# A change to a kernel

A Trainium2 kernel in raw Bass. Each change is traced through the code before it is run; then its result is given, and at the end why.

## The inputs

From the reference program:

~~~python
D_MODEL = 1024
BATCH = 1
SEQ = 256
DEPTH = 1
CHUNK = 64
Q_BLOCK = 128
SB_HEADS = 8
SB_HEAD_DIM = D_MODEL // SB_HEADS
SB_WIDTH = SB_HEADS * SB_HEAD_DIM
RET_HEADS = 4
RET_KEY_DIM = D_MODEL // RET_HEADS
RET_VAL_DIM = D_MODEL // RET_HEADS
RET_QK_WIDTH = RET_HEADS * RET_KEY_DIM
RET_WIDTH = RET_HEADS * RET_VAL_DIM
ROPE_BASE = 10000.0
EPS = 1e-6
SPLIT_SIZES = (SB_WIDTH, SB_WIDTH, SB_WIDTH, SB_WIDTH,
               RET_QK_WIDTH, RET_QK_WIDTH, RET_WIDTH, RET_WIDTH,
               D_MODEL, D_MODEL)
IN_COLS = sum(SPLIT_SIZES)
SPLIT_POINTS = tuple(int(v) for v in np.cumsum(SPLIT_SIZES)[:-1])
MLA_HEADS = 8
QK_NOPE = 64
QK_ROPE = 32
QK_HEAD = QK_NOPE + QK_ROPE
V_HEAD = 64
Q_LORA = 256
KV_LORA = 128
ROPE_THETA = 10000.0
RWKV_HEADS = 8
RWKV_HEAD = 64
RWKV_DIM = RWKV_HEADS * RWKV_HEAD
DECAY_LORA = 64
AAA_LORA = 64
GATE_LORA = 128
GN_EPS = 64e-5
PEER_HEADS = 8
N_KEYS = 128
N_EXPERTS = N_KEYS * N_KEYS
D_KEY = 256
HALF_KEY = D_KEY // 2
TOPK = 16
def setup_inputs(seed=0):
    out = dict(first_inputs(seed))
    for name, value in second_inputs(seed + 1).items():
        if name != "x":
            out[name + "_2"] = value
    return out
def setup_inputs(seed=0):
    import zlib
    import numpy as np
    out = dict(_drawn_inputs(seed))
    spreads = {}
    factors = {'b_merge': 8.0,
     'sb_q_gain': 8.0,
     'sb_k_gain': 8.0,
     'ret_out_gain': 3.529,
     'norm_mix_2': 5.083,
     'q_a_norm_2': 64.0,
     'w_uq_2': 17.644,
     'kv_a_norm_2': 64.0,
     'q_norm_2': 64.0,
     'k_norm_2': 64.0,
     'w_decay_up_2': 64.0,
     'w_aaa_up_2': 3.545,
     'aaa_base_2': 5.002,
     'k_k_2': 64.0,
     'k_a_2': 7.525,
     'r_k_2': 4.091,
     'ln_x_w_2': 64.0,
     'ln_x_b_2': 200.0,
     'norm_ffn_2': 39.168,
     'w_ukv_2': 5.022,
     'w_o_mla_2': 4.987,
     'decay_base_2': 8.0,
     'w_query_2': 8.0,
     'sub_keys1_2': 8.0,
     'sub_keys2_2': 8.0,
     'expert_down_2': 8.0,
     'expert_up_2': 8.0}
    for name, (base, spread) in spreads.items():
        noise = np.random.default_rng([zlib.crc32(name.encode()), seed]).standard_normal(out[name].shape)
        drawn = base * np.exp(spread * noise) if base else spread * noise
        out[name] = __import__('jax').numpy.asarray(drawn.astype(out[name].dtype))
    for name, factor in factors.items():
        out[name] = (out[name] * factor).astype(out[name].dtype)
    return out
~~~

## The kernel

This version passes the check below. Parts that the changes do not touch are left out, as marked.

~~~python
from contextlib import ExitStack
import numpy as np
import concourse.bass as bass
from concourse import mybir
from concourse.alu_op_type import AluOpType as ALU
F32 = mybir.dt.float32
I32 = mybir.dt.int32
U32 = mybir.dt.uint32
F32R = mybir.dt.float32r
ACT = mybir.ActivationFunctionType
AX = mybir.AxisListType.X
P = 128
S = 256
TT = S // P
D = 1024
KT = D // P
CW = 512
EPS = 1e-6
SB_H, SB_D = 8, 128
RET_H, RET_D, CHUNK = 4, 256, 64
# ... lines 21 to 23 left out
RD = RH * RN
# ... lines 25 to 29 left out
Q_, K_, V_, G_, RQ, RK, RV, RG, M1, M2 = range(10)
# ... lines 31 to 71 left out
    at, where = 0, {}
# ... lines 73 to 78 left out
        self.used, self.at = [0] * 8, {}
    def use(self, key, b):
        assert key not in self.at, key
        self.at[key] = (b, self.used[b])
        self.used[b] += 1
        return self.at[key]
class Own:
    def __init__(self, eng, sem):
        self.eng, self.sem, self.n = eng, sem, 0
    def settle(self, instruction):
        instruction.then_inc(self.sem, 1)
        self.n += 1
        self.eng.wait_ge(self.sem, self.n)
# ... lines 92 to 94 left out
def program(nc, ctx, I, out):
    pe, v, a, g, sp = nc.tensor, nc.vector, nc.scalar, nc.gpsimd, nc.sync
    def sem(name):
        return ctx.enter_context(nc.semaphore(name))
# ... lines 99 to 101 left out
    v_own, a_own, g_own = Own(v, sem("vector_own")), Own(a, sem("scalar_own")), Own(g, sem("pool_own"))
    tokens_in = [sem("tokens0_in"), sem("tokens1_in")]
# ... lines 104 to 110 stand in the diff
    ada_at = {x: p for p, x in enumerate((1, 3, 5, 7, 11, 13, 14, 16, 18, 19, 21, 24, 26, 28, 29, 31))}
    EARLY, PIECES = len(ada_at), 24
# ... lines 113 to 116 left out
    mod_at = [g * D + h * CW for g in (0, 1, 3, 4, 2, 5) for h in range(2)]
    ada_load = {ada_x[p] + 5: p + 2 for p in range(EARLY - 2)}
    ada_b_load = {row_x[r] + 6: r + 2 for r in range(EARLY // 2 - 2)}
    SPLIT = 26
# ... lines 121 to 125 left out
    h_rounded, h_split, turn_high = sem("h_rounded"), sem("h_split"), sem("turn_high")
# ... lines 127 to 131 left out
    ret_rooted, ret_done, mod_ready, merged_half = sem("ret_rooted"), sem("ret_done"), sem("mod_ready"), sem("merged_half")
    x_half, x_added, aside_free = sem("x_half"), sem("x_added"), sem("aside_free")
# ... lines 134 to 164 left out
    def fill(key, b):
        b, n = psum.use(key, b)
        if n:
            pe.wait_ge(free[b], n)
        return bank[b]
    def filled(key):
        return full[psum.at[key][0]]
    def emptied(key):
        return free[psum.at[key][0]]
    def held(eng, key):
        b, n = psum.at[key]
        eng.wait_ge(full[b], n + 1)
        return bank[b]
    def clear(eng, key):
        b, n = psum.at[key]
        eng.wait_ge(free[b], n + 1)
    side_next, block_next = [0], [0]
    def side(key):
        side_next[0] += 1
        return fill(key, 4 + (side_next[0] - 1) % 4)
    ident = carve("ident", P)
    hT_at = cursor[0]
    hT = carve("hT", KT, S)
    hT_flat = hT.rearrange("p k n -> p (k n)")
    slot_at = cursor[0]
    slot = [carve(f"slot{j}", KT * CW) for j in range(2)]
# ... lines 191 to 196 left out
    X = carve("X", TT, D)
    gt = carve("gt", D)
# ... lines 199 to 202 left out
        at, n = where[name]
        return src[:, at:at + n]
    w_in, w_in2, w_ada, mod_dram = I["w_in"][0], I["w_in_2"][0], I["w_ada_2"][0], I["mod_dram"]
    chunks = [(("in", c), w_in, c * CW, CW) for c in range(20)]
    for name, w in (("sb", "w_branch_sb"), ("ret", "w_branch_ret"), ("out", "w_out")):
        chunks += [((name, c), I[w][0], c * CW, CW) for c in range(2)]
    chunks += [(("mla",), w_in2, 0, MLA_IN)]
    chunks += [(("rw", j), w_in2, MLA_IN + j * CW, CW if j < 3 else 256) for j in range(4)]
    chunks += [(("gate", j), w_in2, GATES + j * CW, CW) for j in range(4)]
    chunks += [(("o_mla",), I["w_o_mla_2"][0], 0, D), (("o_rwkv",), I["w_o_rwkv_2"][0], 0, D)]
    chunks += [(("out2", c), I["w_out_2"][0], c * CW, CW) for c in range(2)]
# ... lines 214 to 219 stand in the diff
        if h % 2:
            held(eng, (*chunks[h // 2][0], 0, 1))
        else:
            eng.wait_ge(half_done, h // 2 + 1)
# ... lines 224 to 230 stand in the diff
        return x[:, at:at + n].unsqueeze(2).broadcast_to([P, n, P])
    P1 = carve("P1", TT, 10, D)
    P1c = P1.rearrange("p t g d -> p t (g d)")
# ... lines 234 to 241 left out
    h_hi = carve("h_hi", KT, S)
    w_hi = [carve(f"w_hi{j}", KT // 2, CW) for j in range(3)]
# ... lines 244 to 249 stand in the diff
    sb_e = [carve(f"sb_e{j}", 3 * P) for j in range(2)]
    sb_p = [carve(f"sb_p{j}", 3 * P) for j in range(2)]
# ... lines 252 to 258 left out
    oa_hi, oa_lo = carve("oa_hi", KT, S), carve("oa_lo", KT, S)
# ... lines 260 to 266 left out
    h_lo = carve("h_lo", KT, S)
    ret_gain, bmerge = P1[:, 0, Q_, :], P1[:, :, K_, :]
    sb_sq = P1[:, :, RV:RG + 1, :]
    sb_sums = stat[:, 0:32].rearrange("p (t g h) -> p t g h", t=TT, g=2)
    merged1, aside1 = P1[:, :, Q_, :], P1[:, :, K_, :]
    ret_o, ret_sq = P1[:, :, RQ, :], P1[:, :, RK, :]
    ret_s = stat[:, 32:40].rearrange("p (t h) -> p t h", t=TT)
    cursor[0] = persistent_top
    P2 = carve("P2", TT, w_in2.shape[1])
# ... lines 276 to 286 left out
    w_gate = carve("w_gate", RD)
# ... lines 288 to 380 left out
    for j, at in enumerate((4 * 4 * D, 5 * 4 * D, 0, 4 * D)):
        cursor[0] = lasting_top + at
        up_hi[j] = carve(f"up_high{j}", D)
# ... lines 384 to 391 left out
    peer_tmp = carve("peer_tmp", TT, D)
# ... lines 393 to 400 left out
    rank_u, rank = carve("rank_u", 2, TP, TOPK, dt=U32), carve("rank", 2, TP, TOPK)
    key_of, sel_key = carve("key_of", 2, TP, TOPK), carve("sel_key", 2, TP, TOPK)
# ... lines 403 to 414 stand in the diff
            b = fill((tag, t, k // 4), 4 + 2 * t + k // 4)
# ... lines 416 to 426 stand in the diff
    def pe_three(o, lhs, lhs_high, rhs, rhs_high, start, stop):
        pe.matmul(o, lhsT=lhs_high.bitcast(F32R), rhs=rhs_high.bitcast(F32R), start=start, stop=False,
# ... lines 429 to 431 left out
        return pe.matmul(o, lhsT=lhs.bitcast(F32R), rhs=rhs_high.bitcast(F32R), start=False, stop=stop,
                         skip_group_check=True)
    def pe_halves(name, hi, lo, t, halves):
        i = chunk_at[name]
        key = (*name, 0, t)
        if key not in psum.at:
            b = block_next[0]
            block_next[0] = (b + 1) % 4
            fill(key, b)
        sums = bank[psum.at[key][0]]
        for half in halves:
            h = 2 * i + half
            pe.wait_ge(w_low_made, h)
            for k in range(KT // 2):
                at = (slice(None), half * KT // 2 + k, slice(t * P, (t + 1) * P))
                m = pe_three(sums, lo[at], hi[at], w_low[h % 4][:, k, :], w_hi[w_high_at[h]][:, k, :],
                             half == 0 and k == 0, half == 1 and k == KT // 2 - 1)
            if half:
# ... lines 450 to 462 stand in the diff
        for t in range(TT):
            b = block_next[0]
            block_next[0] = (b + 1) % 4
            sums = fill(("in", 0, 0, t), b)
# ... lines 467 to 472 left out
    def pe_ada_row(r, b):
        row = fill(("ada", r), b)[0:1, :]
# ... lines 475 to 480 left out
    def pe_sb_turn(i, j):
        b = fill(("sbT", i, j), 4 + j)
        pe.wait_ge(sb_normed, 2 * i + j + 1)
        for qk in range(2):
            for t in range(TT):
                m = pe.transpose(b[:, (2 * qk + t) * P:(2 * qk + t + 1) * P], sb_n[j][:, t, qk, :], ident)
        m.then_inc(filled(("sbT", i, j)), 1)
    def pe_sb_score(i, j):
        z, q, k = fill(("sbz", i, j), 6 + j), sb_T[j][:, 0, :], sb_T[j][:, 1, :]
# ... lines 490 to 528 left out
    def pe_first_block():
# ... lines 530 to 533 left out
        for x in range(40):
# ... lines 535 to 546 left out
            if x == 39:
                for j in range(2):
                    clear(pe, ("sbo", 3, j))
                pe_turn("oaT", tiles_of(P1[:, :, G_, :]))
            if x == 0:
                pe_first_half()
            else:
                for t in range(TT):
                    if x == 1:
                        pe.wait_ge(h_split, 2 * t + 2)
                    pe_halves(("in", x // 2), h_hi, h_lo, t, (x % 2,))
            if x in row_at:
                pe_ada_row(row_at[x], 4 + row_at[x] % 2)
    def pe_merge():
        b = side(("modT",))
        pe.wait_ge(mod_in, 64)
        pe.transpose(b[:, 0:48], mod_rows[0:48, :], ident[0:48, 0:48]).then_inc(filled(("modT",)), 1)
        for c in range(2):
            for t in range(TT):
# ... lines 566 to 585 stand in the diff
        pe_halves(("out", 0), oa_hi, oa_lo, 1, (0, 1))
        pe_features("h2", P2[:, :, 0:D], 2, 0)
        pe_halves(("out", 1), oa_hi, oa_lo, 1, (0, 1))
    def pe_mla_turn(i, j):
        b = fill(("mlaT", i, j), 4 + j)
        pe.wait_ge(mla_staged, 4 * i + j + 1)
        for qk in range(2):
            for t in range(TT):
                m = pe.transpose(b[0:QH, (2 * qk + t) * P:(2 * qk + t + 1) * P], mla_i[j][:, t, qk, :], ident)
        m.then_inc(filled(("mlaT", i, j)), 1)
    def pe_mla_score(i, j):
        z, T = fill(("mlaz", i, j), 4 + j), mla_T[j][0:QH].rearrange("p a n -> p (a n)")
# ... lines 598 to 600 left out
    def pe_mla_keys(i, j):
        b = fill(("mlak", i, j), 4 + j)
        pe.wait_ge(mla_exp, 2 * (4 * i + j) + 2)
        for k in range(3):
            m = pe.transpose(b[:, k * P:(k + 1) * P], mla_w[j][:, k * P:(k + 1) * P], ident)
        m.then_inc(filled(("mlak", i, j)), 1)
    def pe_mla_weigh(i, j):
        o, w = fill(("mlao", i, j), 4 + j), mla_s[j]
        x = [KVm[:, t, (4 * i + j) * P + NOPE:(4 * i + j) * P + NOPE + VH] for t in range(TT)]
        pe.matmul(o[:, 0:VH], lhsT=w[:, 0:P], rhs=x[0], start=True, stop=True)
        pe.matmul(o[:, VH:2 * VH], lhsT=w[:, P:2 * P], rhs=x[0], start=True, stop=False)
        pe.matmul(o[:, VH:2 * VH], lhsT=w[:, 2 * P:], rhs=x[1], start=False, stop=True).then_inc(filled(("mlao", i, j)), 1)
# ... lines 613 to 620 stand in the diff
        pe.wait_ge(lat_normed, 4)
        pe_turn("latT", tiles_of(lat), size=3)
        for t in range(TT):
# ... lines 624 to 630 stand in the diff
                pe_sums(("uq", half, t), latT, w_uq[:, :, half * n:(half + 1) * n], t)
        for half in range(2):
            for t in range(TT):
                pe_sums(("ukv", half, t), latT[:, 2:3, :], w_ukv[:, :, half * CW:(half + 1) * CW], t)
        for j in (2, 3):
            for t in range(TT):
                pe_block(("rw", j), hT, t)
        for i in range(2):
            for q, step in enumerate((None, pe_mla_turn, pe_mla_score, pe_mla_keys)):
# ... lines 640 to 644 left out
                pe_block(("gate", 2 * i + q // 2), hT, q % 2)
# ... lines 646 to 649 left out
        pe_turn("omT", tiles_of(om))
    def pe_rwkv():
        for j, n in ((3, 256), (1, CW), (0, CW), (2, CW)):
            for t in range(TT):
                clear(pe, ("rw", j, 0, t))
                b = side(("shift", j, t))
                at = slice(MLA_IN + j * CW, MLA_IN + j * CW + n)
                m = pe.matmul(b[:, 0:n], lhsT=shift, rhs=P2[:, t, at], start=True, stop=(t == 0))
                if t == 1:
                    m = pe.matmul(b[:, 0:n], lhsT=carry, rhs=P2[:, 0, at], start=False, stop=True)
# ... lines 660 to 662 left out
        for t in range(TT):
# ... lines 664 to 666 left out
            pe.transpose(b[:, 2 * P:3 * P], x[:, 2 * 64:], ident).then_inc(filled(("ldT", t)), 1)
# ... lines 668 to 812 left out
    def pe_mix():
        for k in range(2):
            clear(pe, ("omT", k))
        for part in range(2):
# ... lines 817 to 822 left out
        for part in range(2):
            for t in range(TT):
                pe_block(("o_rwkv",), yT, t, part, 2)
        pe.wait_ge(merged_half, 8)
        pe_turn("m2T", tiles_of(merged2))
        for k in range(4):
            clear(pe, ("m2T", k))
        pe_block(("out2", 0), hT, 0)
        pe_block(("out2", 1), hT, 0)
        pe_block(("out2", 0), hT, 1)
        pe_features("h3", peer_tmp, 4, 0)
        pe_block(("out2", 1), hT, 1)
    def pe_query():
# ... lines 836 to 838 left out
        pe_features("h3", peer_tmp, 4, 1)
        b = fill(("keysT",), 4)
        pe.wait_ge(peer_in, 64)
        for k in range(2):
            m = pe.transpose(b[:, k * P:(k + 1) * P], keys[:, k, :], ident)
# ... lines 844 to 853 left out
    def pe_query_half(c, half):
        name = ("query", c)
# ... lines 856 to 862 stand in the diff
                block_next[0] = (b + 1) % 4
                fill((*name, 0, t), b)
            sums = bank[psum.at[(*name, 0, t)][0]].rearrange("p (a n) -> p a n", a=2)
            for k2 in range(2):
                for k in range(KT):
                    m = pe.matmul(sums[:, k2, tok], lhsT=w[:, k, (2 * t + k2) * P:(2 * t + k2 + 1) * P], rhs=hT[:, k, tok],
# ... lines 869 to 871 left out
        chunk_end[name] = (*name, 0, 1)
# ... lines 873 to 883 left out
    def pe_tile_turn(n):
        pe.wait_ge(down_in[n % 3], 16 * (n // 3 + 1))
        for k4 in range(2):
            b = fill(("turn", n, k4), turn_banks[n % 3][k4])
            for k in range(4):
                m = pe.transpose(b[:, k * P:(k + 1) * P], down_tile[n % 3][:, (4 * k4 + k) * P:(4 * k4 + k + 1) * P], ident)
            m.then_inc(filled(("turn", n, k4)), 1)
    def pe_tile_down(n):
        b = fill(("down", n), 6 + n % 2)[:, 0:S]
# ... lines 893 to 928 left out
    def v_turn(tag, dst, n, size=4):
# ... lines 930 to 935 left out
    def v_rstd(dst, sums, count):
        v.wait_ge(count[0], count[1])
# ... lines 938 to 955 left out
    def v_ada_sum(p):
# ... lines 957 to 966 left out
        elif r > 1:
# ... lines 968 to 990 left out
    def v_split(h):
# ... lines 992 to 1001 stand in the diff
        m = v.tensor_reduce(sb_sums[:, t], sb_sq[:, t].rearrange("p g (h d) -> p g h d", h=SB_H), AX, ALU.add)
# ... lines 1003 to 1008 left out
    def v_sb_norm(i, j):
# ... lines 1010 to 1012 left out
        v.tensor_tensor(sb_n[j], P1[:, :, Q_:K_ + 1, h * SB_D:(h + 1) * SB_D],
# ... lines 1014 to 1028 left out
    def v_sb_weigh(i, j):
        o = held(v, ("sbo", i, j))
        x = P1[:, :, G_, (2 * i + j) * SB_D:(2 * i + j + 1) * SB_D]
        v.tensor_tensor(x, o[:, 0:2 * P].rearrange("p (t d) -> p t d", t=TT), x, ALU.mult).then_inc(emptied(("sbo", i, j)), 1)
    def v_ret_rotate(i, j):
# ... lines 1034 to 1036 left out
        lo, hi = (P1[:, :, RQ:RK + 1, (2 * i + j) * RET_D + h * P:(2 * i + j) * RET_D + (h + 1) * P] for h in range(2))
# ... lines 1038 to 1060 left out
    def v_first_block():
# ... lines 1062 to 1070 left out
        for t in range(TT):
            for k in range(2):
                v.wait_ge(h_rounded, 2 * t + k + 1)
                at = (slice(None), slice(4 * k, 4 * k + 4), slice(t * P, (t + 1) * P))
                v_low(h_lo[at], h_raw[t][:, 4 * k:4 * k + 4, :], h_hi[at]).then_inc(h_split, 1)
# ... lines 1076 to 1119 left out
    def v_gated(name, part, t, gate, to, merged, aside, count):
        at = slice(part * CW, (part + 1) * CW)
        key = name
        if t == 0:
            b = held(v, key)
            m = v.tensor_tensor(to[:, t, at], b, gate(t, at), ALU.mult)
            m.then_inc(emptied(key), 1)
            clear(v, key)
        else:
            clear(v, key)
            m = v.tensor_tensor(to[:, t, at], aside[:, t, at], gate(t, at), ALU.mult)
            if merged is not None:
                v_own.settle(m)
        if merged is not None:
            v.tensor_tensor(merged[:, t, at], merged[:, t, at], aside[:, t, at], ALU.add).then_inc(merged_half, 1)
        elif t == 1:
            m.then_inc(count, 1)
    def v_merge():
# ... lines 1138 to 1151 left out
        for t in range(TT):
            o = ret_o[:, t].rearrange("p (h d) -> p h d", h=RET_H)
            m = v.tensor_tensor(o, o, ret_s[:, t].unsqueeze(2).broadcast_to([P, RET_H, RET_D]), ALU.mult)
        v_own.settle(m)
        v.tensor_tensor(ret_o, ret_o, P1[:, :, RG, :], ALU.mult).then_inc(ret_done, 1)
        v_split(44)
        v.wait_ge(merge_gated, 2)
# ... lines 1159 to 1180 stand in the diff
            b = held(v, ("out", c, 0, 0))
            v.tensor_tensor(X[:, 0, at], X[:, 0, at], b, ALU.add).then_inc(emptied(("out", c, 0, 0)), 1)
        clear(v, ("out", 1, 0, 0))
        v_norm(P2[:, :, 0:D], 2, 0)
        clear(v, ("out", 0, 0, 1))
        v.tensor_tensor(X[:, 1, 0:CW], X[:, 1, 0:CW], aside1[:, 1, 0:CW], ALU.add).then_inc(x_added, 1)
        v_features("h2", modT[:, 4, :], modT[:, 0, :], 0)
        clear(v, ("out", 1, 0, 1))
# ... lines 1189 to 1195 stand in the diff
            v_rstd(r, r, (lat_rooted, j + 1))
        for t in range(TT):
            for j, (c0, n, x) in enumerate(((0, Q_LORA, qa_gain), (Q_LORA, KV_LORA, kva_gain))):
                v.scalar_tensor_tensor(lat[:, t, c0:c0 + n], P2[:, t, c0:c0 + n], stat[:, 48 + 2 * j + t:49 + 2 * j + t],
                                       x, ALU.mult, ALU.mult).then_inc(lat_normed, 1)
            v.scalar_tensor_tensor(kpe[:, t, 0, :], P2[:, t, Q_LORA + KV_LORA:MLA_IN], stat[:, 52 + t:53 + t],
# ... lines 1202 to 1223 left out
    def v_rope(dst, x, heads):
        R = ROPE // 2
        p, q, c = ropet[0][:, :, 0:heads, :], ropet[1][:, :, 0:heads, :], rope_c[:, :, 0:heads, :]
        lo, hi = x[:, :, :, 0:R], x[:, :, :, R:]
# ... lines 1228 to 1252 left out
        for t, at in enumerate((slice(0, P), slice(P, 3 * P))):
# ... lines 1254 to 1265 left out
    def v_mla():
# ... lines 1267 to 1294 left out
        for dst, src, f, x, n, at in ((qh, Qv, 0, q_gain[:, 0:NOPE], NOPE, 0), (qh, Qv, 1, q_gain[:, NOPE:], ROPE, NOPE),
                                      (kh, KVv, 2, k_gain[:, 0:NOPE], NOPE, 0)):
# ... lines 1297 to 1307 left out
        v_take(("rw", 2, 0, 0), P2[:, 0, MLA_IN + 2 * CW:MLA_IN + 3 * CW])
        v_take(("rw", 3, 0, 0), P2[:, 0, MLA_IN + 3 * CW:MLA_IN + 3 * CW + 256])
        for i in range(2):
            for q, step in enumerate((v_mla_stage, v_mla_turn, v_mla_score, v_mla_keys)):
# ... lines 1312 to 1319 left out
                if q % 2 == 0:
                    c = 2 * i + q // 2
                    v_take(("gate", c, 0, 0), P2[:, 0, GATES + c * CW:GATES + (c + 1) * CW])
# ... lines 1323 to 1327 left out
    def v_rwkv():
        for j in range(4):
# ... lines 1330 to 1336 stand in the diff
                v.tensor_tensor(RW[:, t, j * CW:j * CW + n], b[:, 0:n], mu[:, j * CW:j * CW + n],
                                ALU.mult).then_inc(emptied(("shift", j, t)), 1)
# ... lines 1339 to 1464 left out
        for part in range(2):
            for t in range(TT):
                v_gated(("o_mla", part, t), part, t, lambda t, at: gate2(0, t, at), merged2, None, aside2, aside_free)
        for part in range(2):
# ... lines 1469 to 1487 left out
    def v_query():
# ... lines 1489 to 1493 left out
        v_high(hT_high, hT).then_inc(h_high_ready, 1)
# ... lines 1495 to 1573 left out
    def v_choose():
# ... lines 1575 to 1577 left out
        for part in range(5):
            v_picks(0, part)
        held(v, ("query", 3, 0, 1))
        v_low(hT_low, hT, hT_high).then_inc(h_low_ready, 1)
# ... lines 1582 to 1630 left out
    def a_load(dst, src, count):
        a.dma_start(dst, src, allow_slow_non_contiguous=True).then_inc(count, 16)
    def a_take(key, dst):
        b = held(a, key)
        a.copy(dst, b[:, 0:dst.shape[1]]).then_inc(emptied(key), 1)
    def a_turn(tag, dst, n, size=4):
# ... lines 1637 to 1640 left out
    def a_root(dst, sums, n, eps_col, count):
        a.activation(dst, sums, ACT.Sqrt, bias=col[:, eps_col:eps_col + 1], scale=1.0 / n).then_inc(count, 1)
# ... lines 1643 to 1663 left out
    def a_sb_squares():
# ... lines 1665 to 1667 left out
        for t in range(TT):
            a.activation(sb_sq[:, t], P1[:, t, Q_:K_ + 1, :], ACT.Square).then_inc(sb_squared, 1)
    def a_mod_loads():
        for j in range(2):
            a.wait_ge(mod_out[j], 16 * EARLY // 4)
        for n, (at, g) in enumerate(((0, 0), (16, 3))):
            a_load(mod_rows[at:at + 16, :], mod_dram[0, g * D:(g + 2) * D].rearrange("(r p) -> r p", p=P), mod_in)
        a_load(mod_rows[32:40, :], I["norm_mix_2"][0].rearrange("(r p) -> r p", p=P), mod_in)
        a_load(mod_rows[40:48, :], I["norm_ffn_2"][0].rearrange("(r p) -> r p", p=P), mod_in)
# ... lines 1677 to 1692 left out
    def a_ret_weigh(i, j):
        o = held(a, ("reto", i, j))
        h = 2 * i + j
        a.copy(P1[:, :, RQ, h * RET_D:(h + 1) * RET_D], o.rearrange("p (t d) -> p t d", t=TT)
               ).then_inc(emptied(("reto", i, j)), 1)
    def a_split(h):
        a.wait_ge(half_in[h % 4], 16 * (h // 4 + 1))
        used = [g for g in range(1, h) if w_high_at[g] == w_high_at[h]]
# ... lines 1701 to 1708 stand in the diff
    def a_first_block():
        a.wait_ge(constants_set, 3)
        a.activation(cs[:, 0:1], col[:, 0:1], ACT.Sqrt)
        for t in range(TT):
            a.wait_ge(tokens_in[t], 16)
            a_squares(P1[:, :, Q_, :], 0, t)
        for t in range(TT):
            for k in range(2):
                clear(a, ("h1", t, k))
                at = (slice(None), slice(4 * k, 4 * k + 4), slice(t * P, (t + 1) * P))
                a.copy(h_hi[at].bitcast(F32R), h_raw[t][:, 4 * k:4 * k + 4, :]).then_inc(h_rounded, 1)
        a_split(1)
        a.wait_ge(start_in, 48)
        a.activation(cs, cT, ACT.Silu).then_inc(silu_done, 1)
        for x in range(40):
# ... lines 1724 to 1726 left out
            a_split(x + 2)
            if x % 2 == 0 and 0 < x <= 32:
                c = x // 2 - 1
                a_take(("in", c, 0, 1), P1c[:, 1, c * CW:(c + 1) * CW])
# ... lines 1731 to 1746 left out
            if x == 17:
# ... lines 1748 to 1750 left out
                a.activation(P1[:, :, G_, :], P1[:, :, G_, :], ACT.Silu).then_inc(sb_gated, 1)
            if x == 33:
# ... lines 1753 to 1755 left out
                a.activation(P1[:, :, RG, :], P1[:, :, RG, :], ACT.Silu).then_inc(ret_gated, 1)
# ... lines 1757 to 1760 left out
            if x == 39:
                a_turn_split("oaT", oa_hi)
                for j in range(2):
                    clear(a, ("reto", 1, j))
                a.activation(ret_sq, ret_o, ACT.Square).then_inc(ret_squared, 1)
            a_ada_store(x - 2)
    def a_merge():
        a_split(42)
        a_split(43)
        for t in range(TT):
            for c in range(16, 20):
                clear(a, ("in", c, 0, t))
            a.activation(P1[:, t, M1:M2 + 1, :], P1[:, t, M1:M2 + 1, :], ACT.Sigmoid).then_inc(merge_gated, 1)
        a.wait_ge(ret_summed, 1)
        a_root(stat[:, 32:40], stat[:, 32:40], RET_D, 1, ret_rooted)
# ... lines 1776 to 1793 stand in the diff
        for c in range(2):
            a_take(("out", c, 0, 1), aside1[:, 1, c * CW:(c + 1) * CW])
    def a_second_loads():
        for name, ap in (("upto", upto), ("below", below), ("shift", shift), ("carry", carry), ("ends", ends),
                         ("strict", strict), ("incl", incl), ("id64", id64), ("a0", a0), ("levels", levels),
                         ("causal", causal), ("invf", invf)):
            a_load(ap, table(name), second_in)
        a_load(pos, I["positions_2"].rearrange("a (t p) -> p (a t)", p=P), second_in)
        for name, ap in (("q_a_norm_2", qa_gain), ("kv_a_norm_2", kva_gain), ("q_norm_2", q_gain), ("k_norm_2", k_gain)):
            a_load(ap, I[name][0].partition_broadcast(P), second_in)
        a_load(w_uq, I["w_uq_2"][0].rearrange("(k p) n -> p k n", p=P), second_in)
# ... lines 1805 to 1813 stand in the diff
        a_load(mu, I["mu_shift_2"][0].partition_broadcast(P), third_in)
    def a_lat():
        for t in range(TT):
            clear(a, ("mla", 0, t))
        for t in range(TT):
            for j, (c0, n) in enumerate(((0, Q_LORA), (Q_LORA, KV_LORA), (Q_LORA + KV_LORA, ROPE))):
                a_own.settle(a.activation(tmp[:, t, 0:n], P2[:, t, c0:c0 + n], ACT.Square,
                                          accum_out=stat[:, 48 + 2 * j + t:49 + 2 * j + t]))
        for j, n in enumerate((Q_LORA, KV_LORA, ROPE)):
# ... lines 1823 to 1828 left out
    def a_mla_score(i, j):
        for t, at in enumerate((slice(0, P), slice(P, 3 * P))):
# ... lines 1831 to 1837 left out
    def a_mla():
        a.wait_ge(x_added, 2)
        a_squares(P2[:, :, 0:D], 2, 1)
        a_second_loads()
        a_take(("mla", 0, 1), P2[:, 1, 0:MLA_IN])
        a_lat()
        a.wait_ge(angle_ready, 1)
# ... lines 1845 to 1850 stand in the diff
        for half in range(2):
            a_take(("uq", half, 1), Qm[:, 1, half * n:(half + 1) * n])
        for half in range(2):
            a_take(("ukv", half, 1), KVm[:, 1, half * CW:(half + 1) * CW])
# ... lines 1855 to 1862 left out
        for k, n in enumerate((NOPE, ROPE, NOPE)):
            a_root(st[k], st[k], n, 1, qk_rooted)
        a_take(("rw", 2, 0, 1), P2[:, 1, MLA_IN + 2 * CW:MLA_IN + 3 * CW])
        a_take(("rw", 3, 0, 1), P2[:, 1, MLA_IN + 3 * CW:MLA_IN + 3 * CW + 256])
        for i in range(2):
            for q, step in enumerate((None, a_mla_turn, a_mla_score, a_mla_keys)):
# ... lines 1869 to 1871 left out
                if q % 2:
                    c = 2 * i + q // 2
                    a_take(("gate", c, 0, 1), P2[:, 1, GATES + c * CW:GATES + (c + 1) * CW])
# ... lines 1875 to 1917 left out
    def a_mix():
# ... lines 1919 to 1925 left out
        for part in range(2):
            a_take(("o_mla", part, 1), aside2[:, 1, part * CW:(part + 1) * CW])
        for part in range(2):
            a.wait_ge(aside_free, 2 + part + 1)
# ... lines 1930 to 2006 left out
    def g_late_piece(p):
        r, k = p // 2, p % 2 * D // 2
        if p > EARLY:
            g.wait_ge(ada_summed, p)
        g.dma_start(ada_late, w_ada[k:k + D // 2, mod_at[r]:mod_at[r] + CW].rearrange("(k p) n -> p k n", p=P)
                    ).then_inc(ada_late_in, 16)
    def g_late_bias(r):
        if r > EARLY // 2:
            g.wait_ge(late_out, 16 * (r - EARLY // 2))
        g.dma_start(late_b[0:1, :], I["b_ada_2"][:, mod_at[r]:mod_at[r] + CW]).then_inc(late_b_in, 16)
    def g_late_store(r):
        clear(g, ("ada", r))
        g.dma_start(mod_dram[:, mod_at[r]:mod_at[r] + CW], late_b[0:1, :]).then_inc(late_out, 16)
    def g_late():
        held(g, ("out", 1, 0, 1))
        for j in range(2):
# ... lines 2023 to 2037 stand in the diff
                x = RW[:, t, j * CW:j * CW + n]
                g.tensor_tensor(x, x, P2[:, t, MLA_IN + j * CW:MLA_IN + j * CW + n], ALU.add).then_inc(shifted, 1)
        g_late_store(11)
# ... lines 2041 to 2058 left out
    def s_start():
        sp.dma_start(X[:, 0, :], I["x"][0, 0:P, :]).then_inc(tokens_in[0], 16)
        sp.dma_start(ident, table("ident")).then_inc(start_in, 16)
        sp.dma_start(X[:, 1, :], I["x"][0, P:, :]).then_inc(tokens_in[1], 16)
        sp.dma_start(gain1, I["norm_gain"][0].rearrange("(k p) -> p k", p=P),
                     allow_slow_non_contiguous=True).then_inc(start_in, 16)
        sp.dma_start(cT, I["c_2"][0].rearrange("(k p) -> p k", p=P),
                     allow_slow_non_contiguous=True).then_inc(start_in, 16)
    def s_ada(p):
        r, k = p // 2, p % 2 * D // 2
        if p > 1:
            sp.wait_ge(ada_summed, p - 1)
        sp.dma_start(ada_w[p % 2], w_ada[k:k + D // 2, mod_at[r]:mod_at[r] + CW].rearrange("(k p) n -> p k n", p=P)
                     ).then_inc(ada_in[p % 2], 16)
    def s_ada_b(r):
# ... lines 2074 to 2079 stand in the diff
                half_used(sp, h - 4)
# ... lines 2081 to 2086 stand in the diff
            if h in ada_load:
                s_ada(ada_load[h])
            if h in ada_b_load:
                s_ada_b(ada_b_load[h])
    def s_chunks():
# ... lines 2092 to 2103 stand in the diff
                             zeros.unsqueeze(1).broadcast_to([P, N_KEYS * S // CW, CW])).then_inc(zeroed, 16)
    def s_down(n):
        if n > 2:
            held(sp, ("turn", n - 3, 1))
        sp.dma_start(down_tile[n % 3], I["expert_down_2"][0][n * P:(n + 1) * P, :]).then_inc(down_in[n % 3], 16)
    def s_up(p):
        if p > 3:
            sp.wait_ge(tile_done, p - 3)
        sp.dma_start(up_tile[p % 4], I["expert_up_2"][0][p * P:(p + 1) * P, :]).then_inc(up_in[p % 4], 16)
    def s_coeff(p):
        if p > 3:
            sp.wait_ge(gated, p - 3)
        sp.dma_start(coeff[p % 4], C_dram[p * P * S:(p + 1) * P * S].rearrange("(e n) o -> e (n o)", n=S)
                     ).then_inc(coeff_in[p % 4], 16)
    def s_experts():
        held(sp, ("query", 3, 0, 0))
        held(sp, ("query", 3, 0, 1))
# ... lines 2121 to 2126 left out
        for t in range(TT):
            sp.wait_ge(scattered[t][1], 16 * TOPK * PEER_H // 2)
# ... lines 2129 to 2133 left out
        sp.wait_ge(x_out, 16)
        sp.wait_ge(tile_done, N_KEYS // 2)
        sp.dma_start(X_back, I["x_dram"].rearrange("(t p) d -> p t d", p=P)).then_inc(x_in, 16)
        sp.wait_ge(late_out, 16 * 4)
        sp.dma_start(gt_back, mod_dram[0, 5 * D:6 * D].partition_broadcast(P)).then_inc(x_in, 16)
        for t in range(TT):
            for half in range(2):
                at = slice(half * CW, (half + 1) * CW)
                sp.wait_ge(scaled_ready, 2 * t + half + 1)
                sp.dma_start(out[0, t * P:(t + 1) * P, at], scaled[:, t, at]).then_inc(out_done, 16)
        sp.wait_ge(out_done, 16 * 4)
# ... lines 2145 to 2152 left out
    arrays, I = {}, {}
    def give(name, a):
        arrays[f"in_{name}_dram"] = a
        I[name] = nc.dram_tensor(f"in_{name}_dram", a.shape, mybir.dt.from_np(a.dtype), kind="ExternalInput").ap()
# ... lines 2157 to 2166 left out
~~~

## The check

Each version is built for the chip and then run in the instruction-level simulator with its race detector on. The run must end, and the outputs must be finite and agree with the reference within bounds. A version can fail by a data race, a semaphore race, a deadlock, NaN or inf, wrong values, a read of memory that it has not written, or a refusal by the build. The simulator fills memory that was never written with NaN and refuses most reads of bytes that still belong to an earlier tile.

## Change 1, to the kernel above

~~~diff
--- before.py
+++ after.py
@@ -104,7 +104,7 @@
     start_in, first_in, merge_in, mod_in = sem("start_in"), sem("first_in"), sem("merge_in"), sem("mod_in")
     second_in, third_in, peer_in = sem("second_in"), sem("third_in"), sem("peer_in")
     x_out, x_in, out_done = sem("x_out"), sem("x_in"), sem("out_done")
-    chunk_in = [sem("slot0_in"), sem("slot1_in")]
+    chunk_in, extra_in = [sem("slot0_in"), sem("slot1_in")], sem("extra_in")
     constants_set, silu_done = sem("constants_set"), sem("silu_done")
     squared, rooted, normed, h_biased = sem("squared"), sem("rooted"), sem("normed"), sem("h_biased")
     SB, RET = [12 + 5 * i for i in range(4)], [32, 35]
@@ -214,6 +214,13 @@
     chunks += [(("query", c), I["w_query_2"][0], c * CW, CW) for c in range(4)]
     chunk_at = {name: i for i, (name, *_) in enumerate(chunks)}
     chunk_end = {}
+    def chunk_slot(i):
+        return slot[0] if i == SPLIT else extra_slot if i == SPLIT + 1 else slot[(i + 1) % 2]
+    def chunk_here(eng, i):
+        if i == SPLIT + 1:
+            eng.wait_ge(extra_in, 16)
+        else:
+            eng.wait_ge(chunk_in[0 if i == SPLIT else (i + 1) % 2], 16 * ((i - SPLIT + 1) // 2 + (i == SPLIT)))
     def half_view(h):
         return slot[h // 2 % 2][:, h % 2 * (KT // 2) * CW:(h % 2 + 1) * (KT // 2) * CW].rearrange("p (k n) -> p k n", k=KT // 2)
     def half_used(eng, h):
@@ -224,7 +231,7 @@
     def chunk_view(name):
         i = chunk_at[name]
         n, k = chunks[i][3], chunks[i][1].shape[0] // P
-        return slot[i % 2][:, 0:k * n].rearrange("p (k n) -> p k n", k=k)
+        return chunk_slot(i)[:, 0:k * n].rearrange("p (k n) -> p k n", k=k)
     def tiles_of(x):
         return [x[:, t, k * P:(k + 1) * P] for t in range(TT) for k in range(x.shape[2] // P)]
     def over_tokens(x, at, n):
@@ -244,6 +251,7 @@
     work_top = cursor[0]
     ada_w = [P1[:, j, M1:M2 + 1, :].rearrange("p g d -> p (g d)").rearrange("p (k n) -> p k n", n=CW) for j in range(2)]
     ada_acc = [gt[:, j * CW:(j + 1) * CW] for j in range(2)]
+    extra_slot = P1[:, 1, RQ:RG + 1, :].rearrange("p g d -> p (g d)")
     h_raw = [P1[:, t, K_, :].rearrange("p (k n) -> p k n", k=KT) for t in range(TT)]
     sb_n = [carve(f"sb_n{j}", TT, 2, P) for j in range(2)]
     sb_T = [carve(f"sb_T{j}", 2, TT * P) for j in range(2)]
@@ -403,12 +411,14 @@
     eq = [carve(f"eq{x}", TP, TOPK, TOPK) for x in range(2)]
     cursor[0] = gelu_at
     X_back, gt_back, scaled = carve("X_back", TT, D), carve("gt_back", D), carve("scaled", TT, D)
+    def pe_turn_bank(tag, tiles, k, size=4):
+        b = fill((tag, k), 4 + k % 4)
+        for n in range(size):
+            m = pe.transpose(b[:, n * P:(n + 1) * P], tiles[k * size + n], ident)
+        m.then_inc(filled((tag, k)), 1)
     def pe_turn(tag, tiles, size=4):
-        for k in range(0, len(tiles), size):
-            b = fill((tag, k // size), 4 + (k // size) % 4)
-            for n in range(size):
-                m = pe.transpose(b[:, n * P:(n + 1) * P], tiles[k + n], ident)
-            m.then_inc(filled((tag, k // size)), 1)
+        for k in range(len(tiles) // size):
+            pe_turn_bank(tag, tiles, k, size)
     def pe_features(tag, tmp, base, t):
         pe.wait_ge(normed, base + t + 1)
         for k in range(0, KT, 4):
@@ -416,11 +426,13 @@
             for n in range(4):
                 m = pe.transpose(b[:, n * P:(n + 1) * P], tmp[:, t, (k + n) * P:(k + n + 1) * P], ident)
             m.then_inc(filled((tag, t, k // 4)), 1)
-    def pe_sums(key, lhs, w, t):
+    def pe_sums(key, lhs, w, t, aside=None):
         b = block_next[0]
         block_next[0] = (b + 1) % 4
         sums = fill(key, b)[:, 0:w.shape[2]]
         for k in range(w.shape[1]):
+            if aside and k == 5:
+                aside()
             m = pe.matmul(sums, lhsT=lhs[:, k, t * P:(t + 1) * P], rhs=w[:, k, :],
                           start=(k == 0), stop=(k == w.shape[1] - 1))
         m.then_inc(filled(key), 1)
@@ -450,13 +462,13 @@
                 m.then_inc(filled(key), 1)
             elif t == 1:
                 m.then_inc(half_done, 1)
-    def pe_block(name, lhs, t, part=0, parts=1):
+    def pe_block(name, lhs, t, part=0, parts=1, aside=None):
         i = chunk_at[name]
         if t == 0 and part == 0:
-            pe.wait_ge(chunk_in[i % 2], 16 * ((i - SPLIT) // 2 + 1))
+            chunk_here(pe, i)
         w = chunk_view(name)
         n = w.shape[2] // parts
-        pe_sums((*name, part, t), lhs, w[:, :, part * n:(part + 1) * n], t)
+        pe_sums((*name, part, t), lhs, w[:, :, part * n:(part + 1) * n], t, aside)
         chunk_end[name] = (*name, part, t)
     def pe_first_half():
         pe.wait_ge(half_in[0], 16)
@@ -566,20 +578,33 @@
                 if c == 0:
                     clear(pe, ("oaT", 2 * t))
                     clear(pe, ("oaT", 2 * t + 1))
-                pe_halves(("sb", c), oa_hi, oa_lo, t, (0, 1))
-        pe.wait_ge(ret_done, 1)
-        pe_turn("obT", tiles_of(ret_o))
+                if c and t:
+                    pe_halves(("sb", 1), oa_hi, oa_lo, 1, (0,))
+                    pe.wait_ge(ret_done, 1)
+                    pe_turn("obT", tiles_of(ret_o))
+                    pe_halves(("sb", 1), oa_hi, oa_lo, 1, (1,))
+                else:
+                    pe_halves(("sb", c), oa_hi, oa_lo, t, (0, 1))
         for c in range(2):
             for t in range(TT):
                 if c == 0:
                     clear(pe, ("obT", 2 * t))
                     clear(pe, ("obT", 2 * t + 1))
-                pe_halves(("ret", c), h_hi, h_lo, t, (0, 1))
-        pe.wait_ge(merged_half, 4)
-        pe_turn("mT", tiles_of(merged1))
+                if c and t:
+                    for k, n in ((0, 1), (2, 2)):
+                        pe.wait_ge(merged_half, n)
+                        pe_turn_bank("mT", tiles_of(merged1), k)
+                    pe_halves(("ret", 1), h_hi, h_lo, 1, (0,))
+                    pe.wait_ge(merged_half, 3)
+                    pe_turn_bank("mT", tiles_of(merged1), 1)
+                    pe_halves(("ret", 1), h_hi, h_lo, 1, (1,))
+                else:
+                    pe_halves(("ret", c), h_hi, h_lo, t, (0, 1))
         clear(pe, ("mT", 0))
         clear(pe, ("mT", 1))
         pe_halves(("out", 0), oa_hi, oa_lo, 0, (0, 1))
+        pe.wait_ge(merged_half, 4)
+        pe_turn_bank("mT", tiles_of(merged1), 3)
         pe_halves(("out", 1), oa_hi, oa_lo, 0, (0, 1))
         clear(pe, ("mT", 2))
         clear(pe, ("mT", 3))
@@ -613,8 +638,7 @@
     def pe_mla():
         pe.wait_ge(h_biased, 2)
         pe_block(("mla",), hT, 0)
-        pe_block(("rw", 0), hT, 0)
-        pe_features("h2", P2[:, :, 0:D], 2, 1)
+        pe_block(("rw", 0), hT, 0, aside=lambda: pe_features("h2", P2[:, :, 0:D], 2, 1))
         pe.wait_ge(h_biased, 4)
         pe_block(("mla",), hT, 1)
         pe_block(("rw", 0), hT, 1)
@@ -624,7 +648,7 @@
             pe_block(("rw", 1), hT, t)
         for k in range(2):
             clear(pe, ("latT", k))
-        pe.wait_ge(second_in, 16 * 24)
+        pe.wait_ge(second_in, 16 * 23)
         n = MLA_H * QH // 2
         for half in range(2):
             for t in range(TT):
@@ -856,7 +880,7 @@
         w = chunk_view(name)
         tok = slice(0, S) if half is None else slice(half * P, (half + 1) * P)
         if half != 1:
-            pe.wait_ge(chunk_in[chunk_at[name] % 2], 16 * ((chunk_at[name] - SPLIT) // 2 + 1))
+            chunk_here(pe, chunk_at[name])
         for t in range(2):
             if half != 1:
                 b = block_next[0]
@@ -992,10 +1016,10 @@
         v.wait_ge(w_high, h)
         v_low(w_low[h % 4], half_view(h), w_hi[w_high_at[h]]).then_inc(w_low_made, 1)
     def v_turn_split(tag, hi, lo, n, banks=range(4)):
-        for k in banks:
+        for m, k in enumerate(banks):
             b = held(v, (tag, k))
             at = (slice(None), slice(k % 2 * 4, k % 2 * 4 + 4), slice(k // 2 * P, (k // 2 + 1) * P))
-            v.wait_ge(turn_high, 4 * n + k + 1)
+            v.wait_ge(turn_high, n + m + 1)
             v_low(lo[at], b.rearrange("p (k n) -> p k n", k=4), hi[at]).then_inc(emptied((tag, k)), 1)
     def v_sb_sums(t):
         v.wait_ge(sb_squared, t + 1)
@@ -1159,22 +1183,26 @@
         def sb_part(c):
             for t in range(TT):
                 v_gated(("sb", c, 0, t), c, t, lambda t, at: P1[:, t, M1, at], merged1, None, aside1, aside_free)
+        def v_ret(c, t):
+            v_gated(("ret", c, 0, t), c, t, lambda t, at: P1[:, t, M2, at], aside1, merged1, aside1, None)
         def ret_part(c):
             for t in range(TT):
-                v_gated(("ret", c, 0, t), c, t, lambda t, at: P1[:, t, M2, at], aside1, merged1, aside1, None)
+                v_ret(c, t)
         sb_part(0)
         v_split(45)
+        v_turn_split("obT", h_hi, h_lo, 4)
+        sb_part(1)
         v_split(46)
-        v_turn_split("obT", h_hi, h_lo, 1)
-        sb_part(1)
         v_split(47)
         v_split(48)
         ret_part(0)
         v_split(49)
-        ret_part(1)
-        v_turn_split("mT", oa_hi, oa_lo, 2, (0, 1))
+        v_turn_split("mT", oa_hi, oa_lo, 8, (0, 2))
+        v_ret(1, 0)
+        v_turn_split("mT", oa_hi, oa_lo, 10, (1,))
         v_split(50)
-        v_turn_split("mT", oa_hi, oa_lo, 2, (2, 3))
+        v_ret(1, 1)
+        v_turn_split("mT", oa_hi, oa_lo, 11, (3,))
         v_split(51)
         for c in range(2):
             at = slice(c * CW, (c + 1) * CW)
@@ -1189,7 +1217,7 @@
         v.tensor_tensor(X[:, 1, CW:], X[:, 1, CW:], aside1[:, 1, CW:], ALU.add).then_inc(x_added, 1)
         v.wait_ge(x_added, 2)
     def v_lat():
-        v.wait_ge(second_in, 16 * 24)
+        v.wait_ge(second_in, 16 * 23)
         clear(v, ("mla", 0, 1))
         for j, n in enumerate((Q_LORA, KV_LORA, ROPE)):
             r = stat[:, 48 + 2 * j:50 + 2 * j]
@@ -1330,7 +1358,7 @@
             clear(v, ("rw", j, 0, 1))
         clear(v, ("omT", 1))
         v.memset(ldT[64:65, :, :], 1.0).then_inc(ones_set, 1)
-        v.wait_ge(third_in, 16 * 6)
+        v.wait_ge(third_in, 16 * 7)
         for j, n in ((3, 256), (1, CW), (0, CW), (2, CW)):
             for t in range(TT):
                 b = held(v, ("shift", j, t))
@@ -1701,8 +1729,8 @@
         if used:
             half_used(a, used[-1])
         a.copy(w_hi[w_high_at[h]].bitcast(F32R), half_view(h)).then_inc(w_high, 1)
-    def a_turn_split(tag, hi):
-        for k in range(4):
+    def a_turn_split(tag, hi, banks=range(4)):
+        for k in banks:
             b = held(a, (tag, k))
             at = (slice(None), slice(k % 2 * 4, k % 2 * 4 + 4), slice(k // 2 * P, (k // 2 + 1) * P))
             a.copy(hi[at].bitcast(F32R), b.rearrange("p (k n) -> p k n", k=4)).then_inc(turn_high, 1)
@@ -1776,18 +1804,20 @@
         a_split(44)
         a_split(45)
         a_take(("sb", 0, 0, 1), aside1[:, 1, 0:CW])
+        a_turn_split("obT", h_hi)
+        a_take(("sb", 1, 0, 1), aside1[:, 1, CW:])
         a_split(46)
-        a_turn_split("obT", h_hi)
         a_split(47)
-        a_take(("sb", 1, 0, 1), aside1[:, 1, CW:])
+        a.wait_ge(aside_free, 1)
+        a_take(("ret", 0, 0, 1), aside1[:, 1, 0:CW])
         a_split(48)
         a_split(49)
-        a.wait_ge(aside_free, 1)
-        a_take(("ret", 0, 0, 1), aside1[:, 1, 0:CW])
+        a_turn_split("mT", oa_hi, (0, 2))
+        a_turn_split("mT", oa_hi, (1,))
+        a_split(50)
         a.wait_ge(aside_free, 2)
         a_take(("ret", 1, 0, 1), aside1[:, 1, CW:])
-        a_split(50)
-        a_turn_split("mT", oa_hi)
+        a_turn_split("mT", oa_hi, (3,))
         a_split(51)
         clear(a, ("out", 1, 0, 0))
         a_squares(P2[:, :, 0:D], 2, 0)
@@ -1805,9 +1835,11 @@
         a_load(w_ukv, I["w_ukv_2"][0].rearrange("(k p) n -> p k n", p=P), second_in)
         a_load(lora[0:64, 0, :], I["w_decay_up_2"][0], second_in)
         a_load(lora[0:64, 1, :], I["w_aaa_up_2"][0], second_in)
-        a_load(w_gate, I["w_gate_up_2"][0], second_in)
         a_load(lora[64:65, 0, :], I["decay_base_2"], second_in)
         a_load(lora[64:65, 1, :], I["aaa_base_2"], second_in)
+    def a_third_loads():
+        clear(a, ("rw", 0, 0, 1))
+        a_load(w_gate, I["w_gate_up_2"][0], third_in)
         for name in ("k_k_2", "k_a_2", "ln_x_w_2", "ln_x_b_2"):
             a_load(vec[name], I[name][0].partition_broadcast(P), third_in)
         a_load(vec["r_k_2"], I["r_k_2"][0].rearrange("h d -> (h d)").partition_broadcast(P), third_in)
@@ -1845,6 +1877,7 @@
         a.activation(cosv, cosv, ACT.Sin).then_inc(sines_ready, 1)
         a.activation(sinv, angle, ACT.Sin).then_inc(sines_ready, 1)
         a_take(("rw", 0, 0, 1), P2[:, 1, MLA_IN:MLA_IN + CW])
+        a_third_loads()
         a_turn("latT", by_tile(latT, 3), 2, 3)
         a_take(("rw", 1, 0, 1), P2[:, 1, MLA_IN + CW:MLA_IN + 2 * CW])
         n = MLA_H * QH // 2
@@ -2023,15 +2056,15 @@
             g.wait_ge(mod_out[j], 16 * EARLY // 4)
         g_late_bias(8)
         g_late_piece(16)
-        for r in range(8, 12):
-            g_late_piece(2 * r + 1)
-            if r < 11:
-                g_late_piece(2 * r + 2)
-                g_late_store(r)
-                g_late_bias(r + 1)
+        g_late_piece(17)
+        for r in range(8, 11):
+            g_late_piece(2 * r + 2)
+            g_late_piece(2 * r + 3)
+            g_late_store(r)
+            g_late_bias(r + 1)
     def g_rwkv():
         g.wait_ge(x_added, 2)
-        g.wait_ge(third_in, 16 * 6)
+        g.wait_ge(third_in, 16 * 7)
         for j, n in ((3, 256), (1, CW), (0, CW), (2, CW)):
             for t in range(TT):
                 clear(g, ("shift", j, t))
@@ -2074,6 +2107,9 @@
         if r > 1:
             sp.wait_ge(mod_out[r % 2], 16 * (r // 2))
         sp.dma_start(ada_b[r % 2][0:1, :], I["b_ada_2"][:, mod_at[r]:mod_at[r] + CW]).then_inc(ada_b_in[r % 2], 16)
+    def s_extra():
+        name, w, c0, n = chunks[SPLIT + 1]
+        sp.dma_start(chunk_view(name), w[:, c0:c0 + n].rearrange("(k p) n -> p k n", p=P)).then_inc(extra_in, 16)
     def s_halves():
         for h in range(2 * SPLIT):
             if h > 3:
@@ -2081,6 +2117,9 @@
             name, w, c0, n = chunks[h // 2]
             rows = slice(h % 2 * D // 2, (h % 2 + 1) * D // 2)
             sp.dma_start(half_view(h), w[rows, c0:c0 + n].rearrange("(k p) n -> p k n", p=P)).then_inc(half_in[h % 4], 16)
+            if h == 2 * SPLIT - 1:
+                held(sp, ("obT", 3))
+                s_extra()
             if h in (2, 3):
                 s_ada(h - 2)
                 s_ada_b(h - 2)
@@ -2092,12 +2131,18 @@
         for i, (name, w, c0, n) in enumerate(chunks):
             if i < SPLIT:
                 continue
-            if i < SPLIT + 2:
+            if i == SPLIT + 1:
+                continue
+            if i == SPLIT:
                 half_used(sp, 2 * (i - 2))
                 half_used(sp, 2 * (i - 2) + 1)
+            elif i == SPLIT + 2:
+                half_used(sp, 2 * (SPLIT - 1))
+                half_used(sp, 2 * (SPLIT - 1) + 1)
             else:
-                held(sp, chunk_end[chunks[i - 2][0]])
-            sp.dma_start(chunk_view(name), w[:, c0:c0 + n].rearrange("(k p) n -> p k n", p=P)).then_inc(chunk_in[i % 2], 16)
+                held(sp, chunk_end[chunks[SPLIT if i == SPLIT + 3 else i - 2][0]])
+            count = chunk_in[0 if i == SPLIT else (i + 1) % 2]
+            sp.dma_start(chunk_view(name), w[:, c0:c0 + n].rearrange("(k p) n -> p k n", p=P)).then_inc(count, 16)
             if name == ("o_rwkv",):
                 sp.wait_ge(zeros_set, 1)
                 sp.dma_start(C_dram.rearrange("(p a b) o -> p a (b o)", p=P, b=CW),
~~~

### Trace

1. Hunks in order.
- `extra_in` is a new semaphore. `chunk_slot`, `chunk_here` and `chunk_view` remap weight chunks 26 to 42 over slot0, slot1 and `extra_slot`.
- `extra_slot` is `P1[:, 1, RQ:RG + 1, :]`.
- `pe_turn_bank` is split out of `pe_turn`. `pe_sums` and `pe_block` gain `aside`, called at k == 5.
- `pe_merge` interleaves obT and mT turns with halves.
- `pe_mla` puts the h2 features (banks 6, 7) inside rw 0, and the `second_in` threshold becomes 23.
- `v_turn_split` changes the meaning of n. `v_merge` and `a_merge` are reordered.
- `w_gate` moves to `third_in` (threshold 7) behind `clear(a, ("rw", 0, 0, 1))`.
- `g_late` is reordered. `s_extra` and `s_chunks` follow the new slots.

2. Chunk indices: in 0-19, sb 20-21, ret 22-23, out 24-25, mla 26, rw 27-30, gate 31-34, o_mla 35, o_rwkv 36, out2 37-38, query 39-42. Slots: 26 in slot0, 27 in extra, 28 in slot1, 29 in slot0, 30 in slot1. Waits: 26 gives 16*(0+1)=16; 28 gives 16*(3//2)=16 on slot1; 29 gives 32 on slot0; 30 gives 32 on slot1; 31 gives 48. For 39, 16*(14//2)=112, the seventh slot0 load (26, 29, 31, ..., 39). `s_chunks` uses the same index expression. Counts agree.

3. Slot reuse. Chunk 26 waits halves 48, 49, the previous slot0 data. Chunk 28 waits 50, 51 in slot1. Chunk 29 waits the end of chunk 26. Chunk 30 waits `chunks[28]`. Each wait names the true last reader. Query 3 now sits in slot1 instead of slot0. `s_experts` holds both query 3 keys before its loads; overlays in left-out lines cannot be checked.

4. Is `extra_slot` dead when `s_extra` writes it? Its size is 4*1024 = 4096 columns, equal to KT*CW, so the shape is legal. RQ is `ret_o`, last read by the obT transposes; `held(sp, ("obT", 3))` covers them. RG is read by the multiply that increments `ret_done`, on which PE waits before obT. RK is reduced before `ret_summed`. RV was consumed by earlier PE work. Ordered.

5. Who writes those bytes before rw 0 finishes? P2 is carved from `persistent_top`, 2*4256 = 8512 columns. If P1 starts there as well, extra begins at 14336, so P2 misses it. The buffers after P2 are left out. `w_gate` and the third loads wait for rw 0 of tile 1 to be emptied, which follows the last PE read. Placement of `ada_late`, `tmp`, the second-load targets and any fourth `w_hi` is unseen; the printed lines show no overlap.

6. Load counts. Second: 12 tables, pos, 4 gains, w_uq, w_ukv, lora 2, bias rows 2 = 23. Third: w_gate, 4 vec, r_k, mu = 7. Thresholds 23 and 7 match in PE, v and g. PE meets `w_gate` only in the RWKV part, behind v and g work that has waited for 7 on `third_in`; its exact line is left out.

7. PE order through sb and obT. Does stopping sb 1 tile 1 after half 0 break accumulation? `if key not in psum.at` keeps the bank, start holds only for half 0 k 0, and the transposes go to banks 4 to 7. The Trainium skill's PSUM page clears bits only in the written bank, so the sum survives. `ret_done` comes from v before `v_split(44)`, so PE does not wait on anything that follows its own work.

8. ACT: `a_split(44)`, `a_split(45)`, take sb 0, turn obT, take sb 1. Splits 44 and 45 need old `w_hi` users; with a three-buffer ring these are halves 41 and 42, both done before obT. The true `w_high_at` is left out. v: sb 0, split 45, obT waiting `turn_high` 5..8 (oaT gave 4, assuming its hidden call passes 0), sb 1, splits 46 to 48. `a_split(46)` would need half 43, and PE completes it after obT without v. No cycle.

9. mT tiles: bank 0 is t0 low columns, 1 is t0 high, 2 is t1 low, 3 is t1 high. `merged_half` becomes 1 for (c0,t0), 2 for (c0,t1), 3 for (c1,t0), 4 for (c1,t1). PE turns 0 at 1, 2 at 2, 1 at 3, 3 at 4: the right values each time.

10. Possible cycle in ret 1: PE waits 2, turns 0 and 2, does half 46, then waits 3. v must pass `v_split(49)` and `turn_high` 9, 10 before `v_ret(1, 0)`. ACT's split 49 needs at most half 46, given already, then turns (0, 2). v then gives 3; PE turns bank 1; ACT gives 11; PE runs half 47; ACT splits 50 and takes ret 1; v gives 4; PE turns bank 3 after out 0 tile 0, which needs lows 48 and 49, both made. ACT gives 12, v waits 11+0+1 = 12. The chain runs through.

11. Overwrites of `oa_hi`: mT banks fill after all sb matmuls, and the out matmuls clear 0 and 1 first, then 2 and 3 for tile 1. `h_hi` is rewritten by obT after the in blocks and is untouched by mT. ACT's take of ret 0 waits `aside_free` 1, of ret 1 waits 2; both protect the v reads of `aside1`.

12. `aside` in rw 0: at k 5, `pe_features` waits `normed` 4 and fills banks 6 and 7, while the sum is in banks 0-3. `normed` 4 needs ACT squares after `x_added` and v's norm. Would v take rw 0 tile 0 first? That line is left out; if the norm stands first, as the h2 dependency suggests, no cycle arises.

13. `g_late`: pieces 16, 17, then 18, 19, store 8, bias 9; 20, 21, store 9, bias 10; 22, 23, store 10, bias 11; store 11 stays in `g_rwkv`. Piece 19 waits `ada_summed` 19, which needs piece 18 and, in front of it, row 8 with bias 8 already loaded. Piece 21 waits 21: row 9 needs bias 9, issued before. Single buffer `ada_late` is reloaded only after each sum, and `late_b` only after its store through `late_out`. Complete and live.

14. SP: `s_extra` follows load 51, which already waits ret 1 tile 1, so obT 3 is long full. The load of chunk 26 queues behind it without a cycle. `half_used` still gets `half_done` once per chunk at tile 1.

15. Weighing: no fault follows from the printed lines. The riskiest access is the DMA into `extra_slot`, closed in front by `held(sp, ("obT", 3))` and behind by `clear(a, ("rw", 0, 0, 1))`. Remaining doubt is hidden layout, a race if some second-block buffer reaches that region early, and v's order in `v_mla`. The forecast is a pass.

Verdict before the run: it passes the check (chance of passing: 75 in 100).

### Result

The version passed the check.

## Why change 1 passed

A near version failed with a data race:

~~~text
RaceCondition: Single-core race (core 0)
READ(slot0_51) without proper synchronization with prior op WRITE(slot0_51) that updates slot0_in to 32, but this READ only waited on slot0_in >= 16. The prior op is SDMA packets on HWDGE queue of SP (qSPDynamicHW) engines 0,1,2,3,4,5,6,7,8,9,10,11,12,13,14,15 (#84 on engine 0).
Prior Instruction I-17625 :  SP DMACopy wait:S[bank2_full]>=14 out=[dt.float32@slot0_51_set:[[4096, 128], [512, 8], [1, 512]]] in=[dt.float32@in_w_in_2_dram_set+1440:[[4256, 128], [544768, 8], [1, 512]]] queue=qSPDynamicHW mode=Copy oob_is_err=True cce_op=AluOpType.bypass single_packet=False ant_dge_precooked=True  update:S[slot0_in]+=16
[cut]
~~~

From that version to this one:

~~~diff
--- before.py
+++ after.py
@@ -221,5 +221,5 @@
             eng.wait_ge(extra_in, 16)
         else:
-            eng.wait_ge(chunk_in[0 if i == SPLIT else (i + 1) % 2], 16 * ((i - SPLIT) // 2 + (i == SPLIT)))
+            eng.wait_ge(chunk_in[0 if i == SPLIT else (i + 1) % 2], 16 * ((i - SPLIT + 1) // 2 + (i == SPLIT)))
     def half_view(h):
         return slot[h // 2 % 2][:, h % 2 * (KT // 2) * CW:(h % 2 + 1) * (KT // 2) * CW].rearrange("p (k n) -> p k n", k=KT // 2)
~~~

The easiest place to break is the count that `chunk_here` waits for, since `extra_slot` takes chunk 27 out of the two-slot rotation. The slot0 loads are chunks 26, 29, 31, up to 39 and 41, each adding 16 to `slot0_in`. Chunk 29 is therefore the second and needs 32. The printed line gives `16 * ((i - SPLIT + 1) // 2 + (i == SPLIT))`: 16*(4//2) = 32 for 29, 48 for 31, and 16*(0+1) = 16 for 26. For slot1, chunks 28 and 30 give 16 and 32.

The near version had `(i - SPLIT) // 2`, so chunk 29 gave 16*(3//2) = 16, a value already reached by the load of chunk 26. Its message says the read "only waited on slot0_in >= 16" while the write "updates slot0_in to 32". The source offset 1440 is `MLA_IN + j * CW` = 416 + 2*512, which is `("rw", 2)`, chunk 29. Even chunks gave the same count in both versions, so only the slot0 chunks after 26 were short.

The rule comes from the message and the DMA page: a read is ordered after the load it consumes once its engine has waited, itself or through another engine's signal, for the full increment of that load; the count of an earlier load is not enough.

The new DMA into `extra_slot` is held in front by `held(sp, ("obT", 3))`, and the read by `eng.wait_ge(extra_in, 16)`.

The trace in hindsight. The forecast was right. Step 2 decided it: it evaluated the wait for chunk 29, where the near version failed, as 32, and the wait for chunk 39, the seventh slot0 load, as 112. Steps 3, 4, 5, 6, 8 and 12 leaned on left-out lines: the overlays after query 3, the readers of RV and RK, the buffers behind P2, the reader of `w_gate`, the `w_high_at` ring and the order in `v_mla`. The pass settles for the simulator that no race or deadlock arises there; it does not give the layout or the ring itself, and settles nothing about a chip.

To carry over. When one load is moved out of an alternating two-slot rotation, recount for each later chunk which load on its slot's semaphore it is, and compare that with the wait formula for odd and even indices separately.
